# A change to a kernel

A Trainium2 kernel in raw Bass. Each change is traced through the code before it is run; then its result is given, and at the end why.

## The inputs

From the reference program:

~~~python
D_MODEL = 2048
BATCH = 1
SEQ = 256
DEPTH = 1
DEC_BATCH = 8
DEC_SEQ = 1
PAST_LEN = 2048
PAGE_SIZE = 128
CONV_WIDTH = D_MODEL // 2
RET_WIDTH = D_MODEL - CONV_WIDTH
RET_HEADS = 8
RET_HEAD_DIM = RET_WIDTH // RET_HEADS
CONV_K = 3
RET_CHUNK = 128
ROPE_BASE = 10000.0
IN_WIDTH = 3 * CONV_WIDTH + 4 * RET_WIDTH
PEER_HEADS = 8
PEER_NKEYS = 128
PEER_N = PEER_NKEYS * PEER_NKEYS
PEER_QDIM = 256
PEER_HALF = PEER_QDIM // 2
PEER_TOPK = 16
PEER_TOKEN_BLOCK = 128
EPS = 1e-6
GN_EPS = 1e-5
kernel_name = "hymba_conv_retention_peer_step"
_drawn_inputs = setup_inputs
def setup_inputs(seed: int = 0) -> dict:
    key = jax.random.key(seed)
    ks = jax.random.split(key, 16)
    f32 = jnp.float32
    nrm = lambda k, s, sc: jax.random.normal(k, s, f32) * sc
    return {
        'x_prompt': nrm(ks[0], (BATCH, SEQ, D_MODEL), 1.0),
        'x_sample': nrm(ks[1], (DEC_BATCH, DEC_SEQ, D_MODEL), 1.0),
        'state_conv': nrm(ks[2], (DEPTH, DEC_BATCH, CONV_K - 1, CONV_WIDTH), 1.0),
        'state_ret': nrm(ks[3], (DEPTH, DEC_BATCH, RET_HEADS, RET_HEAD_DIM, RET_HEAD_DIM), 1.0),
        'norm_mix_g': 1.0 + nrm(ks[4], (DEPTH, D_MODEL), 0.02),
        'w_in': nrm(ks[5], (DEPTH, D_MODEL, IN_WIDTH), D_MODEL ** -0.5),
        'conv_w': nrm(ks[6], (DEPTH, CONV_K, CONV_WIDTH), CONV_K ** -0.5),
        'ret_gn_g': 1.0 + nrm(ks[7], (DEPTH, RET_WIDTH), 0.02),
        'ret_gn_b': nrm(ks[8], (DEPTH, RET_WIDTH), 0.02),
        'w_out': nrm(ks[9], (DEPTH, D_MODEL, D_MODEL), D_MODEL ** -0.5),
        'norm_ffn_g': 1.0 + nrm(ks[10], (DEPTH, D_MODEL), 0.02),
        'peer_w_q': nrm(ks[11], (DEPTH, D_MODEL, PEER_HEADS * PEER_QDIM), D_MODEL ** -0.5),
        'peer_sub_keys': nrm(ks[12], (DEPTH, PEER_HEADS, 2, PEER_NKEYS, PEER_HALF), PEER_HALF ** -0.5),
        'peer_u': nrm(ks[13], (DEPTH, PEER_N, D_MODEL), D_MODEL ** -0.5),
        'peer_v': nrm(ks[14], (DEPTH, PEER_N, D_MODEL), PEER_HEADS ** -0.5),
        'norm_final_g': 1.0 + nrm(ks[15], (D_MODEL,), 0.02),
    }
def setup_inputs(seed=0):
    import zlib
    import numpy as np
    out = dict(_drawn_inputs(seed))
    spreads = {}
    factors = {'ret_gn_g': 11.877, 'ret_gn_b': 12.096, 'norm_final_g': 20.664, 'norm_ffn_g': 12.939}
    for name, (base, spread) in spreads.items():
        noise = np.random.default_rng([zlib.crc32(name.encode()), seed]).standard_normal(out[name].shape)
        drawn = base * np.exp(spread * noise) if base else spread * noise
        out[name] = __import__('jax').numpy.asarray(drawn.astype(out[name].dtype))
    for name, factor in factors.items():
        out[name] = (out[name] * factor).astype(out[name].dtype)
    return out
~~~

## The kernel

This version passes the check below. Parts that the changes do not touch are left out, as marked.

~~~python
from contextlib import ExitStack, contextmanager
import numpy as np
import concourse.bass as bass
from concourse import mybir
F32 = mybir.dt.float32
F32R = mybir.dt.float32r
U32 = mybir.dt.uint32
BF16 = mybir.dt.bfloat16
ALU = mybir.AluOpType
ACT = mybir.ActivationFunctionType
AX = mybir.AxisListType
P = 128
D = 2048
NPROMPT, NSAMPLE = 256, 8
T = NPROMPT + NSAMPLE
CH = D // P
HEADS = 8
HD = 128
PAST = 2048
NK, TOPK = 128, 16
SETS = 2 * HEADS
PICKS = HEADS * TOPK
EPS, GN_EPS = 1e-6, 1e-5
HALF = 8
HCOLS = HALF * P
RING = 4
BANKS = 4
GROUP = 8
GROUPS = NK // GROUP
QUARTER = 32
GQ = QUARTER // GROUP
QUARTERS = NK // QUARTER
# ... lines 33 to 40 stand in the diff
W_Q = W_OUT + T_OUT
W_U0 = W_Q + T_Q
W_MAIN = W_U0 + GROUP
# ... lines 44 to 52 stand in the diff
ROW_STARTS = [sum(ROW_LENGTHS[:a]) for a in range(TOPK)]
TOK = ((0, 128), (128, 128), (256, 8))
ROWS = ((P, slice(0, 2)), (NSAMPLE, slice(2, 3)))
CHUNK_ORDER = [HEADS * part + h for h in range(HEADS) for part in (5, 4, 3, 6)] + \
              [HEADS * part + j for j in range(HEADS) for part in (2, 1, 0)]
CONSTS = {}
def layout_consts():
    at = 0
# ... lines 61 to 72 left out
        at, n = CONSTS[name]
# ... lines 74 to 77 left out
    half = HD // 2
# ... lines 79 to 101 left out
        self.eng, self.sem, self.base, self.k = eng, sem, 0, 0
    def did(self, ins):
        ins.then_inc(self.sem, 1)
        self.k += 1
    def wait(self):
        self.eng.wait_ge(self.sem, self.base + self.k)
    @contextmanager
    def fori(self, lo, hi, per):
        base, k = self.base, self.k
        with self.eng.Fori(lo, hi) as i:
            self.base, self.k = base + k + (i - lo) * per, 0
            yield i
            assert self.k == per, f"{self.k} chained instructions in the loop's body, not {per}"
        self.base, self.k = base, k + (hi - lo) * per
def build(nc, halves, xT, conv_state, ret_state, norm_mix, conv_w, gn_g, gn_b, norm_ffn, keysT, norm_fin,
          consts, out_yT, out_conv, out_pret, out_sret):
    with ExitStack() as ctx:
        def sb(name, shape, dt=F32, scope=ctx):
            return scope.enter_context(nc.sbuf_tensor(name, shape, dt))
        def sem(name):
            return ctx.enter_context(nc.semaphore(name))
        raw = sb("raw", [P, RING, HALF, P])
        whi = sb("whi", [P, RING, HALF, P], F32R)
        wlo = sb("wlo", [P, RING, HALF, P], F32R)
        xhi = sb("xhi", [P, CH, T], F32R)
        xlo = sb("xlo", [P, CH, T], F32R)
# ... lines 128 to 137 left out
        pair = sb("pair", [P, 2, T])
# ... lines 139 to 166 left out
        us = sb("us", [P, 3, NSAMPLE], F32, mix)
        sconv = sb("sconv", [P, HEADS, 2, NSAMPLE], F32, mix)
# ... lines 169 to 176 stand in the diff
        gated1 = sb("gated1", [P, 2, PARTS, GB, QUARTER], BF16)
        onehot2 = sb("onehot2", [P, 2, GB, P], BF16)
        def carver(region):
            at = [0]
            def carve(*shape):
                n = int(np.prod(shape))
                at[0] += n
                assert at[0] <= QUARTER * T
                names = " ".join("abcd"[:len(shape)])
# ... lines 186 to 192 stand in the diff
        sc2 = carve(2, NK)
        best4 = carve(2, 4, TOPK)
        idx4 = carve(2, 4, TOPK).bitcast(U32)
        sval = carve(2, HEADS, 2, TOPK)
        sidx = carve(2, HEADS, 2, TOPK)
        cand1 = carve(2, NCAND)
        cand2 = carve(2, NCAND)
        pval = carve(2, TOPK)
        ppos = carve(2, TOPK).bitcast(U32)
        idle = carve(1)
        rows_sb = carve(2, TOPK)
        samp = carve(HEADS, 2, NK)
        packed = carve(2, NK)
# ... lines 206 to 212 stand in the diff
        marks = carve(SETS * TOPK * TOPK // 2).bitcast(BF16)
        marked = carve(SETS * TOPK * TOPK // 2).bitcast(BF16)
        twin = carve(SETS * TOPK).bitcast(BF16).rearrange("p (m d) -> p m d", d=2)
        row_of = carve(SETS, TOPK)
        keys1 = carve(SETS * TOPK // 2).bitcast(BF16)
        keys2 = carve(SETS * TOPK // 2).bitcast(BF16)
# ... lines 219 to 228 left out
        pickv, pick1, pick2 = (picks[:, n] for n in range(3))
        pgate = carve(3, HEADS, TOPK)
# ... lines 231 to 233 left out
        bank = [ctx.enter_context(nc.psum_tensor(f"bank{b}", [P, 512], F32)) for b in range(8)]
        ones, ident, iota = (keep[:, CONSTS[n][0]:sum(CONSTS[n])] for n in ("ones", "ident", "iota"))
# ... lines 236 to 238 left out
        raw_full = [sem(f"raw_full{s}") for s in range(RING)]
        hi_done = sem("hi_done")
        lo_done = sem("lo_done")
        half_used = sem("half_used")
        bank_free = [sem(f"bank_free{b}") for b in range(BANKS)]
# ... lines 244 to 270 left out
        q_ready = sem("q_ready")
        sc_done = sem("sc_done")
        sc_ready = sem("sc_ready")
        top_done = sem("top_done")
# ... lines 275 to 277 left out
        gate_shift = sem("gate_shift")
        gate_exp = sem("gate_exp")
        picks_ready = sem("picks_ready")
        picks_turned = sem("picks_turned")
# ... lines 282 to 287 stand in the diff
        conv_stored = sem("conv_stored")
        dve_step = sem("dve_step")
        block = ctx.enter_context(nc.Block())
        def steps_of(h):
            if not isinstance(h, int):
                return True, True, True
# ... lines 294 to 299 stand in the diff
            for c in range(4):
# ... lines 301 to 310 stand in the diff
            sp.wait_ge(stored, 4 * 16)
            sp.wait_ge(conv_stored, 16)
            sp.wait_ge(st_stored, 32 * HEADS)
# ... lines 314 to 349 left out
        def _(act):
# ... lines 351 to 356 left out
            def ahead(r, k):
                hi_half(r, 2 * k + 2)
                hi_half(r, 2 * k + 3)
# ... lines 360 to 440 left out
            def scores_out(j, b):
# ... lines 442 to 445 left out
                nc.scalar.copy(samp_sets[0:NSAMPLE, bass.ds(j, 1)],
                               bank[4 + b][0:NSAMPLE, 2 * NK:3 * NK].unsqueeze(1)).then_inc(sc_ready, 1)
            r0 = W_Q // 2
            act.wait_ge(keys_in, 32)
            def query_tiles(i):
                for k in range(4):
                    ahead(r0 + i * 2, k)
                    tile_done(r0 + i * 2, k)
                    first = isinstance(i, int) and i == 0
                    if not (first and k < 2):
                        act.wait_ge(sc_done, i * 4 + k - 1)
                    nc.scalar.copy(qs[:, k % 2], bank[k][:, 0:T]).then_inc(q_ready, 1)
                    if not (first and k == 0):
                        scores_out(i * 4 + k - 1, (k - 1) % 2)
            query_tiles(0)
# ... lines 461 to 506 stand in the diff
        def _(pe):
            def half(r, off, out, mh, ml, start, stop, waits=()):
                s = off % RING
                pe.wait_ge(lo_done, RING * r + off + 1)
                for c in range(HALF):
                    for sem_, need in (waits[c] if c in waits else ()):
                        pe.wait_ge(sem_, need)
                    nc.tensor.matmul(out, whi[:, s, c], mh[c], start=start and c == 0, stop=False)
                    nc.tensor.matmul(out, whi[:, s, c], ml[c], start=False, stop=False)
                    mm = nc.tensor.matmul(out, wlo[:, s, c], mh[c], start=False, stop=stop and c == HALF - 1)
                mm.then_inc(half_used, 1)
# ... lines 518 to 521 left out
            def tile(r, k, o4, off, hi_, lo_, waits=({}, {}), between=None):
                out_free(o4, off)
                b = bank[off % BANKS][:, 0:T]
                half(r, 2 * k, b, [hi_[:, c, :] for c in range(HALF)], [lo_[:, c, :] for c in range(HALF)],
                     True, False, waits[0])
                if between:
                    between()
                half(r, 2 * k + 1, b, [hi_[:, HALF + c, :] for c in range(HALF)],
                     [lo_[:, HALF + c, :] for c in range(HALF)], False, True, waits[1])
# ... lines 531 to 627 left out
            def query_tiles(i):
                first = isinstance(i, int) and i == 0
                for k in range(4):
                    w = norm_waits(CH // 2) if first and k == 0 else ({}, {})
                    if first:
                        pe.wait_ge(x1_ready, CH - BANKS + k + 1)
                    else:
                        pe.wait_ge(q_ready, i * 4 + k - 3)
# ... lines 636 to 643 left out
                    half(r, 2 * k + 1, b, [xhi[:, HALF + c, :] for c in range(HALF)],
                         [xlo[:, HALF + c, :] for c in range(HALF)], False, True, w[1])
            query_tiles(0)
# ... lines 647 to 667 stand in the diff
                    pe.wait_ge(gb_out, n - 1)
                for t in range(GB):
                    o = bank[4 + e][:, t * QUARTER:(t + 1) * QUARTER]
                    for part in range(PARTS):
# ... lines 672 to 714 stand in the diff
            v = nc.vector
            ch = Chain(dve, dve_step)
            def lo_half(r, off):
                s = off % RING
                dve.wait_ge(hi_done, RING * r + off + 1)
                v.tensor_tensor(wlo[:, s], raw[:, s], whi[:, s].bitcast(F32), ALU.subtract).then_inc(lo_done, 1)
            def ahead(r, k):
                lo_half(r, 2 * k + 2)
                lo_half(r, 2 * k + 3)
            def tile_done(r, k):
                dve.wait_ge(half_used, RING * r + 2 * k + 2)
# ... lines 726 to 856 left out
            with ch.fori(0, HEADS // 4, 4 * 7) as i:
                r, o4 = W_CONV // 2 + i * 6, W_CONV // BANKS + i * 3
                for j in range(4):
# ... lines 860 to 887 left out
                    ch.wait()
                    v.tensor_tensor(yv[:], yv[:], bank[bb][:, 0:T], ALU.mult).then_inc(bank_free[bb], 1)
                    dve.wait_ge(bank_free[bb], o4 + (3 * j + 2) // BANKS + 1)
                    split_y(HEADS + c)
            with dve.Fori(0, CH // 4) as i:
                for k in range(4):
# ... lines 894 to 897 left out
                    v.tensor_tensor(c, bank[k][:, 0:T].unsqueeze(1), c, ALU.add).then_inc(x1_ready, 1)
            mean_square(1.0 / D, EPS, bank[7][:, 0:T], [(sq_used, 2 * CH)])
            reciprocal_root(HEADS + 2)
            normalise(1)
# ... lines 902 to 908 stand in the diff
                ch.did(last)
                hold()
                for t in every:
# ... lines 912 to 917 stand in the diff
                ch.did(last)
                hold()
# ... lines 920 to 933 stand in the diff
                for t in range(2):
# ... lines 935 to 937 left out
                    last = v.tensor_copy(sidx[:, t, heads], i4)
# ... lines 939 to 946 left out
                        keep_sets(i - 1)
# ... lines 948 to 957 stand in the diff
                for a0, na, nb in RECTS:
                    shape = middle + [na, nb]
                    k = len(middle)
                    place = (slice(None),) * k
                    o = out[place + (slice(at, at + na * nb),)]
                    o = o.rearrange("p (a b) -> p a b", a=na) if k == 1 else o.rearrange("p h (a b) -> p h a b", a=na)
                    last = v.tensor_tensor(o, first[place + (slice(a0, a0 + na),)].unsqueeze(k + 1).to_broadcast(shape),
                                           second[place + (slice(0, nb),)].unsqueeze(k).to_broadcast(shape), ALU.add)
                    at += na * nb
                return last
            def compare(n, m, with_, op):
                shape = [n, m * TOPK, TOPK // 2, 2]
                return v.tensor_tensor(marks[0:n, 0:m * TOPK * TOPK].rearrange("p (q a d) -> p q a d", a=TOPK // 2, d=2),
# ... lines 971 to 984 stand in the diff
                    return x.rearrange("p m k -> p (m k)").unsqueeze(2).to_broadcast([n, m * TOPK, 2])
                v.tensor_copy(lists(keys1)[:, :, 0:1], ids1[:, :, 0:1])
                v.tensor_tensor(lists(keys1)[:, :, 1:], ids1[:, :, 1:], ids1[:, :, :TOPK - 1], ALU.subtract)
                v.tensor_copy(lists(keys2), ids2)
                ch.did(v.tensor_copy(twin[0:n, 0:m * TOPK], pairs(places)))
# ... lines 990 to 1040 stand in the diff
                nt = t.stop - t.start
# ... lines 1042 to 1050 stand in the diff
            ch.did(last)
            ch.wait()
            for n, t in ROWS:
                last = v.reciprocal(precip[0:n, t], ptotal[0:n, t])
            ch.did(last)
            ch.wait()
            for n, t in ROWS:
                nt = t.stop - t.start
                last = v.tensor_tensor(pgate[0:n, t], pexp[0:n, t],
                                       precip[0:n, t].unsqueeze(3).to_broadcast([n, nt, HEADS, TOPK]), ALU.mult)
            last.then_inc(picks_ready, 1)
            dve.wait_ge(picks_turned, 1)
            def twice(x):
                return x.unsqueeze(2).to_broadcast([P, T, 2])
            v.tensor_copy(i1T[:], twice(bank[4][:, 0:T]))
            v.tensor_copy(i2T[:], twice(bank[5][:, 0:T]))
            ch.did(v.tensor_copy(gate_parts[:, 0], twice(bank[6][:, 0:T])))
            ch.wait()
            ch.did(v.tensor_tensor(gate_rest[:, 0], bank[6][:, 0:T], gate_parts[:, 0, :, 0], ALU.subtract))
            ch.wait()
            ch.did(v.tensor_copy(gate_parts[:, 1], twice(gate_rest[:, 0])))
            ch.wait()
            ch.did(v.tensor_tensor(gate_parts[:, 2], twice(gate_rest[:, 0]), gate_parts[:, 1], ALU.subtract))
            ch.wait()
            def batch_in(q, n, b, e):
                first = isinstance(n, int) and n == 0
                if not (isinstance(n, int) and n < 2):
                    dve.wait_ge(gb_used, n - 1)
# ... lines 1079 to 1087 left out
                ch.wait()
                shape = [P, GB, QUARTER // 2, 2]
                for part in range(PARTS):
                    last = v.tensor_tensor(gated1[:, e, part].rearrange("p t (a d) -> p t a d", d=2),
                                           onehot1[:].rearrange("p t (a d) -> p t a d", d=2),
# ... lines 1093 to 1119 stand in the diff
                v.tensor_tensor(acc[:, j, :], bank[off % BANKS][:, 0:T], acc[:, j, :], ALU.add)\
                    .then_inc(bank_free[off % BANKS], 1)
# ... lines 1122 to 1151 stand in the diff
                for j in (2 * k, 2 * k + 1):
                    add_out(r, k, j, j)
            mean_square(1.0 / D, EPS, bank[7][:, 0:T], [(sq_used, 3 * CH)])
            reciprocal_root(HEADS + 3)
            for b in range(4):
                for c in range(4 * b, 4 * b + 4):
                    last = v.scalar_tensor_tensor(out=acc[:, c, :], in0=acc[:, c, :], scalar=gains[:, 2, c:c + 1],
                                                  in1=rstd, op0=ALU.mult, op1=ALU.mult)
                last.then_inc(y_out, 1)
# ... lines 1161 to 1174 left out
    halves = np.empty((2 * TILES, P, HALF, P), f)
# ... lines 1176 to 1184 left out
        at = W_MAIN + g * TILES_ROUND
# ... lines 1186 to 1219 left out
~~~

## The check

Each version is built for the chip and then run in the instruction-level simulator with its race detector on. The run must end, and the outputs must be finite and agree with the reference within bounds. A version can fail by a data race, a semaphore race, a deadlock, NaN or inf, wrong values, a read of memory that it has not written, or a refusal by the build. The simulator fills memory that was never written with NaN and refuses most reads of bytes that still belong to an earlier tile. The race detector takes semaphore waits and drains, with what follows from them, as order. Queue order serves between TensorE's matmuls and transposes, except in the row-tile case below; on another engine it does not order a compute instruction's write after an earlier compute instruction's read, whatever the distance. It also counts as data races, when nothing orders them, two engines on one PSUM bank and 32-partition quadrant, reads included; two matmuls from different row tiles of one tiling mode into one bank and quadrant; and two Pool instructions in which different Q7 cores both read or both write the same 16 partitions, the cores being counted from each operand's start partition. A wait on an engine's compute instruction covers its earlier compute instructions. Most reads of SBUF or PSUM bytes last written under another tensor's name are refused, padding included.

## Change 1, to the kernel above

~~~diff
--- before.py
+++ after.py
@@ -33,8 +33,10 @@
 GB = 11
 BATCHES = T // GB
 BSLOTS = (1, 4, 6, 9, 12, 14)
+SHORT_SLOTS = (1, 2, 3, 4, 5, 6)
 PARTS = 3
-assert BATCHES == GQ * len(BSLOTS)
+assert BATCHES == GQ * len(BSLOTS) == GQ * len(SHORT_SLOTS)
+LEAD = 2 * GQ
 T_HEADS, T_CONV, T_OUT, T_Q = 4 * HEADS, 3 * HEADS, CH, SETS
 W_CONV = T_HEADS
 W_OUT = W_CONV + T_CONV
@@ -44,9 +46,16 @@
 TILES_ROUND = 2 * GROUP
 TILES = W_MAIN + (GROUPS - 1) * TILES_ROUND + GROUP
 OUTS_ROUND = GROUP + CH
+C_LEAD = W_U0
+C_MAIN = C_LEAD + LEAD * GROUP
+C_TAIL = C_MAIN + LEAD * TILES_ROUND
+assert C_TAIL + (GROUPS - LEAD) * GROUP == TILES
 FREED_U0 = (T_HEADS + T_CONV) // BANKS
-FREED_MAIN = FREED_U0 + GROUP // BANKS
+FREED_MAIN = FREED_U0 + LEAD * GROUP // BANKS
+FREED_TAIL = FREED_MAIN + LEAD * OUTS_ROUND // BANKS
 CONST_LOADS = 8
+EXP_AT = 15
+TURN_AT = 27
 RECTS = ((0, 1, 16), (1, 3, 8), (4, 4, 3), (8, 8, 1))
 NCAND = sum(na * nb for _, na, nb in RECTS)
 ROW_LENGTHS = [nb for _, na, nb in RECTS for _ in range(na)]
@@ -169,8 +178,10 @@
         conv_out = sb("conv_out", [P, HEADS, 2 + 2 * NSAMPLE], F32, mix)
         yv = sb("yv", [P, T], F32, mix)
         mix.close()
-        gates = sb("gates", [P, 2, QUARTER, T])
-        gel = sb("gel", [P, GROUP, T])
+        hid = sb("hid", [P, 2 * QUARTER, T])
+        scope = ExitStack()
+        route_mem = sb("route_mem", [P, QUARTER * T], F32, scope)
+        scope.close()
         wexp_hi = sb("wexp_hi", [P, GROUP, T], F32R)
         wexp_lo = sb("wexp_lo", [P, GROUP, T], F32R)
         onehot1 = sb("onehot1", [P, GB, QUARTER], BF16)
@@ -186,7 +197,7 @@
                 return region[:, at[0] - n:at[0]].rearrange(f"p ({names}) -> p {names}",
                                                             **dict(zip("abcd", shape)))
             return carve
-        carve = carver(gates[:, 1].rearrange("p a t -> p (a t)"))
+        carve = carver(hid[:, QUARTER:2 * QUARTER].rearrange("p a t -> p (a t)"))
         keys_sb = carve(SETS, NK)
         qs = carve(2, T)
         sc = carve(2, 2, NK)
@@ -206,7 +217,7 @@
         packed2 = carve(2, NK)
         pshift = carve(3, HEADS, TOPK)
         pexp = carve(3, HEADS, TOPK)
-        carve = carver(gates[:, 0].rearrange("p a t -> p (a t)"))
+        carve = carver(route_mem[:])
         cand = carve(2, HEADS, NCAND)
         places = carve(2, HEADS, TOPK)
         rows16 = carve(TOPK).bitcast(BF16).rearrange("p (n a) -> p n a", n=2)
@@ -282,6 +293,7 @@
         gb_ready = sem("gb_ready")
         gb_used = sem("gb_used")
         gb_out = sem("gb_out")
+        wh_ready = sem("wh_ready")
         w_ready = sem("w_ready")
         y_out = sem("y_out")
         stored = sem("stored")
@@ -294,6 +306,17 @@
             return h < HEADS, 1 <= h <= HEADS, h >= 2
         def tokens_of(b):
             return bass.ds(b * GB, GB)
+        def slot_of(g, k):
+            return bass.ds((g % LEAD) * GROUP + k, 1)
+        def expanded(buf):
+            if buf is None:
+                return wexp_hi, wexp_lo
+            return xhi[:, buf * GROUP:(buf + 1) * GROUP], xlo[:, buf * GROUP:(buf + 1) * GROUP]
+        def u_tile(g):
+            return W_U0 if isinstance(g, int) and g == 0 else W_MAIN + (g - 1) * TILES_ROUND
+        def v_tile(g):
+            last = isinstance(g, int) and g == GROUPS - 1
+            return W_MAIN + g * TILES_ROUND + (0 if last else GROUP)
         @block.sync
         def _(sp):
             sp.dma_start(keep[:], consts[:, 0:KEEP]).then_inc(keep_in, 16)
@@ -301,10 +324,28 @@
                 sp.dma_start(acc[:, 4 * c:4 * c + 4, :], xT[:, 4 * c:4 * c + 4, :]).then_inc(x_in[c], 16)
             for s in range(RING):
                 sp.dma_start(raw[:, s], halves[s]).then_inc(raw_full[s], 16)
-            with sp.Fori(1, 2 * TILES // RING) as r:
+            def fetch(n, at):
                 for s in range(RING):
-                    sp.wait_ge(lo_done, r * RING + s - (RING - 1))
-                    sp.dma_start(raw[:, s], halves[r * RING + s]).then_inc(raw_full[s], 16)
+                    sp.wait_ge(lo_done, n + s - (RING - 1))
+                    sp.dma_start(raw[:, s], halves[at + s]).then_inc(raw_full[s], 16)
+            turns = 2 * GROUP // RING
+            with sp.Fori(1, 2 * (C_LEAD + GROUP) // RING) as r:
+                fetch(r * RING, r * RING)
+            with sp.Fori(1, LEAD) as g:
+                for i in range(turns):
+                    fetch(2 * (C_LEAD + g * GROUP) + i * RING, 2 * u_tile(g) + i * RING)
+            with sp.Fori(0, LEAD) as g:
+                n = 2 * (C_MAIN + g * TILES_ROUND)
+                for i in range(turns):
+                    fetch(n + i * RING, 2 * u_tile(g + LEAD) + i * RING)
+                for i in range(turns):
+                    fetch(n + 2 * GROUP + i * RING, 2 * v_tile(g) + i * RING)
+            with sp.Fori(LEAD, GROUPS - 1) as g:
+                for i in range(turns):
+                    fetch(2 * (C_TAIL + (g - LEAD) * GROUP) + i * RING, 2 * v_tile(g) + i * RING)
+            g = GROUPS - 1
+            for i in range(turns):
+                fetch(2 * (C_TAIL + (g - LEAD) * GROUP) + i * RING, 2 * v_tile(g) + i * RING)
             for c in range(4):
                 sp.wait_ge(y_out, c + 1)
                 sp.dma_start(out_yT[:, 4 * c:4 * c + 4, :], acc[:, 4 * c:4 * c + 4, :]).then_inc(stored, 16)
@@ -461,46 +502,63 @@
             with act.Fori(1, SETS // 4) as i:
                 query_tiles(i)
             scores_out(SETS - 1, (SETS - 1) % 2)
-            def gelu_out(r, k, w_need):
+            def gelu_out(r, k, g):
                 tile_done(r, k)
-                if w_need is not None:
-                    act.wait_ge(w_ready, w_need)
                 b = k % BANKS
-                nc.scalar.activation(gel[:, k], bank[b][:, 0:T], ACT.Gelu).then_inc(bank_free[b], 1)
-            for k in range(GROUP):
-                ahead(W_U0 // 2, k)
-                gelu_out(W_U0 // 2, k, None)
-            act.wait_ge(gate_shift, 1)
-            nc.scalar.activation(pexp[:, 0:2], pshift[:, 0:2], ACT.Exp)
-            nc.scalar.activation(pexp[0:NSAMPLE, 2], pshift[0:NSAMPLE, 2], ACT.Exp).then_inc(gate_exp, 1)
-            def batch_out(q, n, b, even):
-                act.wait_ge(gb_used, n + 1)
-                src = bank[4 + even][:, 0:GB * QUARTER].rearrange("p (t a) -> p a t", t=GB)
-                nc.scalar.copy(gates[:, q % 2, :, tokens_of(b)], src).then_inc(gb_out, 1)
-            with act.Fori(0, BATCHES // 2) as i:
-                for e in range(2):
-                    batch_out(0, i * 2 + e, i * 2 + e, e)
-            def rounds(q, g, rr, build):
-                r = W_MAIN // 2 + g * (TILES_ROUND // 2)
+                nc.scalar.activation(hid[:, slot_of(g, k)], bank[b][:, 0:T].unsqueeze(1), ACT.Gelu)\
+                    .then_inc(bank_free[b], 1)
+            for g in range(GQ):
+                for k in range(GROUP):
+                    r = (C_LEAD + g * GROUP) // 2
+                    ahead(r, k)
+                    if g * GROUP + k == EXP_AT:
+                        act.wait_ge(gate_shift, 1)
+                        nc.scalar.activation(pexp[:, 0:2], pshift[:, 0:2], ACT.Exp)
+                        nc.scalar.activation(pexp[0:NSAMPLE, 2], pshift[0:NSAMPLE, 2], ACT.Exp).then_inc(gate_exp, 1)
+                    gelu_out(r, k, g)
+            act.wait_ge(picks_turned, 1)
+            with act.Fori(GQ, LEAD) as g:
+                for k in range(GROUP):
+                    r = C_LEAD // 2 + g * (GROUP // 2)
+                    ahead(r, k)
+                    gelu_out(r, k, g)
+            def weigh_hi(g, k, q, freed, buf):
+                if k == 0:
+                    act.wait_ge(half_used, freed)
+                    act.wait_ge(gb_out, (q + 1) * BATCHES)
+                nc.scalar.copy(expanded(buf)[0][:, k:k + 1], hid[:, slot_of(g, k)]).then_inc(wh_ready, 1)
+            def rounds(g, q, after):
+                r = C_MAIN // 2 + g * (TILES_ROUND // 2)
                 for k in range(TILES_ROUND):
                     ahead(r, k)
+                    if k < GROUP:
+                        weigh_hi(g, k, q, RING * r, None)
+                    elif after:
+                        weigh_hi(g + 1, k - GROUP, q + 1, RING * r + 2 * GROUP, 0)
                     if 0 < k <= GROUP:
-                        gelu_out(r, k - 1, g * GROUP + k)
-                    if build and k - 1 in BSLOTS:
-                        slot = BSLOTS.index(k - 1)
-                        b = rr * len(BSLOTS) + slot
-                        batch_out(q + 1, (q + 1) * BATCHES + b, b, slot % 2)
-            with act.Fori(0, QUARTERS - 1) as q:
-                with act.Fori(0, GQ) as rr:
-                    rounds(q, q * GQ + rr, rr, True)
-            with act.Fori(0, GQ - 1) as rr:
-                rounds(QUARTERS - 1, (QUARTERS - 1) * GQ + rr, rr, False)
-            r = W_MAIN // 2 + (GROUPS - 1) * (TILES_ROUND // 2)
+                        act.wait_ge(w_ready, g * GROUP + k)
+                        gelu_out(r, k - 1, g + LEAD)
+            def v_round(g, q, buf):
+                r = C_TAIL // 2 + (g - LEAD) * (GROUP // 2)
+                for k in range(GROUP):
+                    ahead(r, k)
+                    weigh_hi(g + 1, k, q, RING * r, 1 - buf)
+            with act.Fori(0, GQ) as g:
+                rounds(g, 0, False)
+            with act.Fori(GQ, LEAD - 1) as g:
+                rounds(g, 1, False)
+            rounds(LEAD - 1, 1, True)
+            with act.Fori(0, GQ // 2) as i:
+                for e in range(2):
+                    v_round(LEAD + i * 2 + e, 2 + (i if e else 0), e)
+            for g in range(LEAD + GQ, GROUPS - 1):
+                v_round(g, 3, g % 2)
+            r = C_TAIL // 2 + (GROUPS - 1 - LEAD) * (GROUP // 2)
             for c in range(CH):
                 if c % 2 == 0 and c // 2 < GROUP - 1:
                     ahead(r, c // 2)
                 act.wait_ge(bank_free[c % BANKS],
-                            FREED_MAIN + (GROUPS - 1) * (OUTS_ROUND // BANKS) + c // BANKS + 1)
+                            FREED_TAIL + (GROUPS - 1 - LEAD) * (CH // BANKS) + c // BANKS + 1)
                 squares_of(c, 2 * CH + c, acc[:, c, :])
             root(HEADS + 3)
         @block.tensor
@@ -647,21 +705,6 @@
             with pe.Fori(1, SETS // 4) as i:
                 query_tiles(i)
             score(SETS - 1, (SETS - 1) % 2)
-            for k in range(GROUP):
-                if k < BANKS:
-                    pe.wait_ge(q_ready, SETS - BANKS + k + 1)
-                    b = bank[k][:, 0:T]
-                    for s in range(2):
-                        half(W_U0 // 2, 2 * k + s, b, [xhi[:, s * HALF + c, :] for c in range(HALF)],
-                             [xlo[:, s * HALF + c, :] for c in range(HALF)], s == 0, s == 1)
-                else:
-                    tile(W_U0 // 2, k, FREED_U0, k, xhi, xlo)
-            pe.wait_ge(picks_ready, 1)
-            for b, src in ((4, pick1), (5, pick2), (6, pgate)):
-                for t, (t0, n) in enumerate(TOK):
-                    flat = src[:, t].rearrange("p h k -> p (h k)")
-                    mm = nc.tensor.transpose(bank[b][:, t0:t0 + n], flat[0:n], ident[0:n, 0:n])
-            mm.then_inc(picks_turned, 1)
             def batch(n, e):
                 pe.wait_ge(gb_ready, n + 1)
                 if not (isinstance(n, int) and n < 2):
@@ -672,43 +715,82 @@
                         mm = nc.tensor.matmul(o, onehot2[:, e, t], gated1[:, e, part, t],
                                               start=part == 0, stop=part == PARTS - 1)
                 mm.then_inc(gb_used, 1)
-            for n in range(2):
-                batch(n, n)
-            with pe.Fori(1, BATCHES // 2) as i:
-                for e in range(2):
-                    batch(i * 2 + e, e)
-            def v_tiles(r, k0, o4, off0, g, hook):
+            for k in range(GROUP):
+                if k < BANKS:
+                    pe.wait_ge(q_ready, SETS - BANKS + k + 1)
+                    b = bank[k][:, 0:T]
+                    for s in range(2):
+                        half(C_LEAD // 2, 2 * k + s, b, [xhi[:, s * HALF + c, :] for c in range(HALF)],
+                             [xlo[:, s * HALF + c, :] for c in range(HALF)], s == 0, s == 1)
+                else:
+                    tile(C_LEAD // 2, k, FREED_U0, k, xhi, xlo)
+            def lead_tile(g, k):
+                tile(C_LEAD // 2 + g * (GROUP // 2), k, FREED_U0 + g * (GROUP // BANKS), k, xhi, xlo)
+            with pe.Fori(1, TURN_AT // GROUP) as g:
+                for k in range(GROUP):
+                    lead_tile(g, k)
+            for n in range(TURN_AT // GROUP * GROUP, TURN_AT):
+                lead_tile(n // GROUP, n % GROUP)
+            pe.wait_ge(picks_ready, 1)
+            for b, src in ((4, pick1), (5, pick2), (6, pgate)):
+                for t, (t0, n) in enumerate(TOK):
+                    flat = src[:, t].rearrange("p h k -> p (h k)")
+                    mm = nc.tensor.transpose(bank[b][:, t0:t0 + n], flat[0:n], ident[0:n, 0:n])
+            mm.then_inc(picks_turned, 1)
+            for n in range(TURN_AT, QUARTER):
+                lead_tile(n // GROUP, n % GROUP)
+            def lead_group(g, first):
+                for k in range(GROUP):
+                    lead_tile(g, k)
+                    if k in SHORT_SLOTS:
+                        slot = SHORT_SLOTS.index(k)
+                        n = slot if first else (g - GQ) * len(SHORT_SLOTS) + slot
+                        batch(n, slot % 2)
+            lead_group(GQ, True)
+            with pe.Fori(GQ + 1, LEAD) as g:
+                lead_group(g, False)
+            def v_tiles(r, k0, o4, off0, g, buf, hook):
+                w_hi, w_lo = expanded(buf)
                 for k in range(GROUP):
                     for s in range(2):
                         off = off0 + 2 * k + s
                         out_free(o4, off)
                         w = {0: [(w_ready, (g + 1) * GROUP)]} if k == 0 and s == 0 else {}
-                        half(r, 2 * (k0 + k) + s, bank[off % BANKS][:, 0:T], [wexp_hi[:, c] for c in range(GROUP)],
-                             [wexp_lo[:, c] for c in range(GROUP)], True, True, w)
+                        half(r, 2 * (k0 + k) + s, bank[off % BANKS][:, 0:T], [w_hi[:, c] for c in range(GROUP)],
+                             [w_lo[:, c] for c in range(GROUP)], True, True, w)
                     hook(k0 + k)
-            def rounds(q, g, rr, build):
-                r = W_MAIN // 2 + g * (TILES_ROUND // 2)
+            def rounds(g, rr, n0):
+                r = C_MAIN // 2 + g * (TILES_ROUND // 2)
                 o4 = FREED_MAIN + g * (OUTS_ROUND // BANKS)
                 def hook(k):
-                    if build and k in BSLOTS:
+                    if k in BSLOTS:
                         slot = BSLOTS.index(k)
-                        batch((q + 1) * BATCHES + rr * len(BSLOTS) + slot, slot % 2)
+                        batch(n0 + rr * len(BSLOTS) + slot, slot % 2)
                 for k in range(GROUP):
                     tile(r, k, o4, k, xhi, xlo)
                     hook(k)
-                v_tiles(r, GROUP, o4, GROUP, g, hook)
-            with pe.Fori(0, QUARTERS - 1) as q:
-                with pe.Fori(0, GQ) as rr:
-                    rounds(q, q * GQ + rr, rr, True)
-            with pe.Fori(0, GQ - 1) as rr:
-                rounds(QUARTERS - 1, (QUARTERS - 1) * GQ + rr, rr, False)
-            g = GROUPS - 1
+                v_tiles(r, GROUP, o4, GROUP, g, None, hook)
+            def v_round(g, n0, buf, hook=None):
+                def batches(k):
+                    if n0 is not None and k in SHORT_SLOTS:
+                        slot = SHORT_SLOTS.index(k)
+                        batch(n0 + slot, slot % 2)
+                v_tiles(C_TAIL // 2 + (g - LEAD) * (GROUP // 2), 0, FREED_TAIL + (g - LEAD) * (CH // BANKS), 0, g, buf,
+                        hook or batches)
+            with pe.Fori(0, GQ) as g:
+                rounds(g, g, BATCHES)
+            with pe.Fori(GQ, LEAD) as g:
+                rounds(g, g - GQ, 2 * BATCHES)
+            with pe.Fori(0, GQ // 2) as i:
+                for e in range(2):
+                    v_round(LEAD + i * 2 + e, 3 * BATCHES + (i * 2 + e) * len(SHORT_SLOTS), e)
+            for g in range(LEAD + GQ, GROUPS - 1):
+                v_round(g, None, g % 2)
             def squares_before(k):
                 for c in (2 * k - 2, 2 * k - 1):
                     if c >= 0:
                         add_squares(c, 2 * CH + c)
-            v_tiles(W_MAIN // 2 + g * (TILES_ROUND // 2), 0, FREED_MAIN + g * (OUTS_ROUND // BANKS), 0, g,
-                    squares_before)
+            v_round(GROUPS - 1, None, (GROUPS - 1) % 2, squares_before)
             squares_before(GROUP)
         @block.vector
         def _(dve):
@@ -902,7 +984,15 @@
             def hold():
                 ch.wait()
                 v.memset(idle, 0.0)
-            def top16(vals, idx, src, tmp):
+            paced = [2 * C_LEAD + 2]
+            def pace():
+                n = paced[0]
+                if n < 2 * (C_LEAD + QUARTER) + 2:
+                    lo_half(n // RING, n % RING)
+                    paced[0] = n + 1
+            def no_step():
+                pass
+            def top16(vals, idx, src, tmp, step=no_step):
                 every = range(len(src))
                 for t in every:
                     last = v.max(vals[t][:, 0:8], src[t])
@@ -912,6 +1002,7 @@
                     v.max_index(idx[t][:, 0:8], vals[t][:, 0:8], src[t])
                     last = v.match_replace(tmp[t], vals[t][:, 0:8], src[t], -3.0e38)
                 ch.did(last)
+                step()
                 hold()
                 for t in every:
                     last = v.max(vals[t][:, 8:16], tmp[t])
@@ -920,14 +1011,14 @@
                 for t in every:
                     last = v.max_index(idx[t][:, 8:16], vals[t][:, 8:16], tmp[t])
                 return last
-            def top_set(j, b, k):
+            def top_set(j, b, k, step=no_step):
                 dve.wait_ge(sc_ready, j + 1)
                 if not (isinstance(j, int) and j == 0):
                     dve.wait_ge(top_done, j)
                 ch.wait()
                 v.memset(idle, 0.0)
                 top16([best4[:, t, k] for t in range(2)], [idx4[:, t, k] for t in range(2)],
-                      [sc[:, b, t] for t in range(2)], [sc2[:, t] for t in range(2)]).then_inc(top_done, 1)
+                      [sc[:, b, t] for t in range(2)], [sc2[:, t] for t in range(2)], step).then_inc(top_done, 1)
             def keep_sets(i):
                 dve.wait_ge(top_done, i * 4 + 4)
                 heads = bass.ds(i * 2, 2)
@@ -948,10 +1039,11 @@
             query_tiles(0)
             with ch.fori(1, SETS // 4, 4 * 3 + 1) as i:
                 query_tiles(i)
-            ahead(W_U0 // 2, 0)
-            top_set(SETS - 1, 1, 3)
+            pace()
+            top_set(SETS - 1, 1, 3, pace)
             keep_sets(SETS // 4 - 1)
             ch.wait()
+            pace()
             def sums(out, lists, middle):
                 first, second = lists
                 at = 0
@@ -971,14 +1063,15 @@
                                        twin[0:n, 0:m * TOPK].unsqueeze(2).to_broadcast(shape),
                                        with_[0:n].rearrange("p (a d) -> p a d", d=2).unsqueeze(1).to_broadcast(shape),
                                        op)
-            def marked_sum(out, n, m, values):
+            def marked_sum(out, n, m, values, step):
                 def view(x):
                     return x[0:n, 0:m * TOPK * TOPK].rearrange("p (m k a) -> p m k a", k=TOPK, a=TOPK)
                 ch.did(v.tensor_tensor(view(marked), view(marks), values.to_broadcast([n, m, TOPK, TOPK]), ALU.mult))
+                step()
                 ch.wait()
                 ch.did(v.tensor_reduce(out, view(marked), AX.X, ALU.add))
                 ch.wait()
-            def decode(n, m, places, ids1, ids2, out1, out2):
+            def decode(n, m, places, ids1, ids2, out1, out2, step=no_step):
                 def lists(x):
                     return x[0:n, 0:m * TOPK].rearrange("p (m a) -> p m a", a=TOPK)
                 def pairs(x):
@@ -990,51 +1083,56 @@
                 ch.wait()
                 ch.did(compare(n, m, rows16[:, 0], ALU.is_ge))
                 ch.wait()
-                marked_sum(out1, n, m, lists(keys1).unsqueeze(2))
-                marked_sum(row_of[0:n, 0:m], n, m, rows16[0:n, 1].unsqueeze(1).unsqueeze(1))
+                marked_sum(out1, n, m, lists(keys1).unsqueeze(2), step)
+                marked_sum(row_of[0:n, 0:m], n, m, rows16[0:n, 1].unsqueeze(1).unsqueeze(1), step)
+                step()
                 ch.did(v.tensor_tensor(twin[0:n, 0:m * TOPK], pairs(places), pairs(row_of[0:n, 0:m]), ALU.subtract))
                 ch.wait()
                 ch.did(compare(n, m, iota16[:, 0:TOPK], ALU.is_equal))
                 ch.wait()
-                marked_sum(out2, n, m, lists(keys2).unsqueeze(2))
+                marked_sum(out2, n, m, lists(keys2).unsqueeze(2), step)
             dve.wait_ge(keys_in, 32)
             v.tensor_copy(iota16[:], iota)
             ch.did(v.tensor_copy(rows16, rows_sb))
+            for t in range(2):
+                last = sums(cand[:, t], (sval[:, t, :, 0], sval[:, t, :, 1]), [P, HEADS])
+            ch.did(last)
+            def route(h):
+                sel = slice(h, h + 1)
+                ch.wait()
+                ch.did(v.tensor_copy(cand1.unsqueeze(2), cand[:, :, sel]))
+                hold()
+                ch.did(top16([pval[:, t] for t in range(2)], [ppos[:, t] for t in range(2)],
+                             [cand1[:, t] for t in range(2)], [cand2[:, t] for t in range(2)], pace))
+                ch.wait()
+                v.tensor_copy(pickv[:, 0:2, sel], pval.unsqueeze(2))
+                ch.did(v.tensor_copy(places[:, :, sel], ppos.unsqueeze(2)))
+            for h in range(2):
+                pace()
+                route(h)
+            pace()
             n = HEADS * NSAMPLE
             dve.wait_ge(packed_in, 16 * HEADS)
             last = top16([pkval[0:n, c] for c in range(2)], [pkidx[0:n, c] for c in range(2)],
-                         [packed[0:n, c] for c in range(2)], [packed2[0:n, c] for c in range(2)])
+                         [packed[0:n, c] for c in range(2)], [packed2[0:n, c] for c in range(2)], pace)
             ch.did(last)
             ch.wait()
             ch.did(v.tensor_copy(pkids[0:n, :, 0], pkidx[0:n]))
             ch.did(sums(pkcand[0:n], (pkval[0:n, 0], pkval[0:n, 1]), [n]))
+            pace()
             hold()
             ch.did(top16([pkbest[0:n]], [pkpos[0:n]], [pkcand[0:n]], [pkcand2[0:n]]))
+            pace()
             ch.wait()
             ch.did(v.tensor_copy(pkplaces[0:n, 0], pkpos[0:n]))
             ch.wait()
             decode(n, 1, pkplaces[0:n], pkids[0:n, 0], pkids[0:n, 1], pkpicks[0:n, 1:2], pkpicks[0:n, 2:3])
             v.memset(idle, 0.0).then_inc(packed_done, 1)
-            for t in range(2):
-                last = sums(cand[:, t], (sval[:, t, :, 0], sval[:, t, :, 1]), [P, HEADS])
-            ch.did(last)
-            def route(i, e):
-                h = bass.ds(i * 2 + e, 1)
-                ch.wait()
-                ch.did(v.tensor_copy(cand1.unsqueeze(2), cand[:, :, h]))
-                hold()
-                ch.did(top16([pval[:, t] for t in range(2)], [ppos[:, t] for t in range(2)],
-                             [cand1[:, t] for t in range(2)], [cand2[:, t] for t in range(2)]))
-                ch.wait()
-                v.tensor_copy(pickv[:, 0:2, h], pval.unsqueeze(2))
-                ch.did(v.tensor_copy(places[:, :, h], ppos.unsqueeze(2)))
-            ahead(W_U0 // 2, 1)
-            route(0, 0)
-            route(0, 1)
-            with ch.fori(1, HEADS // 2, 2 * 6) as i:
-                for e in range(2):
-                    ahead(W_U0 // 2 + i, e)
-                    route(i, e)
+            pace()
+            for h in range(2, HEADS):
+                pace()
+                route(h)
+            pace()
             ch.wait()
             dve.wait_ge(unpacked_in, 16 * HEADS)
             for n, t in ROWS:
@@ -1042,9 +1140,16 @@
                 last = v.tensor_tensor(pshift[0:n, t], pickv[0:n, t],
                                        pickv[0:n, t, :, 0:1].to_broadcast([n, nt, HEADS, TOPK]), ALU.subtract)
             last.then_inc(gate_shift, 1)
-            def all_heads(x):
-                return x.rearrange("p t h k -> p (t h) k")
-            decode(P, SETS, all_heads(places), all_heads(sidx[:, :, :, 0]), all_heads(sidx[:, :, :, 1]), all_heads(pick1[:, 0:2]), all_heads(pick2[:, 0:2]))
+            assert paced[0] <= 2 * (C_LEAD + EXP_AT) + 4
+            pace()
+            def some_heads(x, i):
+                return x.rearrange("p t h k -> p (t h) k")[:, 4 * i:4 * i + 4]
+            for i in range(SETS // 4):
+                decode(P, 4, some_heads(places, i), some_heads(sidx[:, :, :, 0], i), some_heads(sidx[:, :, :, 1], i),
+                       some_heads(pick1[:, 0:2], i), some_heads(pick2[:, 0:2], i), pace)
+                pace()
+            while paced[0] < 2 * (C_LEAD + EXP_AT) + 2:
+                pace()
             dve.wait_ge(gate_exp, 1)
             for n, t in ROWS:
                 last = v.tensor_reduce(ptotal[0:n, t], pexp[0:n, t], AX.X, ALU.add)
@@ -1093,27 +1198,32 @@
                                            gate_parts[:, part, tokens_of(b)].unsqueeze(2).to_broadcast(shape),
                                            ALU.mult)
                 last.then_inc(gb_ready, 1)
-            for n in range(2):
-                batch_in(0, n, n, n)
-            with ch.fori(1, BATCHES // 2, 2) as i:
-                for e in range(2):
-                    batch_in(0, i * 2 + e, i * 2 + e, e)
-            for b in range(BANKS):
-                dve.wait_ge(bank_free[b], FREED_MAIN)
-            def weigh(q, g, rr, r, k):
-                o4 = FREED_MAIN + (g - 1) * (OUTS_ROUND // BANKS)
-                if k == 0:
-                    dve.wait_ge(half_used, RING * r)
-                    dve.wait_ge(gb_out, (q + 1) * BATCHES)
-                dve.wait_ge(bank_free[k % BANKS], o4 + k // BANKS + 1)
-                if k > 1:
-                    dve.wait_ge(w_ready, g * GROUP + k - 1)
-                gate = gates[:, bass.ds(q % 2, 1), bass.ds(rr * GROUP + k, 1), :].rearrange("p a b t -> p (a b t)")
-                ch.did(v.tensor_tensor(pair[:, k % 2], gel[:, k], gate, ALU.mult))
-                ch.wait()
-                ch.did(v.tensor_copy(wexp_hi[:, k], pair[:, k % 2]))
-                ch.wait()
-                v.tensor_tensor(wexp_lo[:, k], pair[:, k % 2], wexp_hi[:, k].bitcast(F32), ALU.subtract)\
+            def batch_gate(q, n, b, e):
+                dve.wait_ge(gb_used, n + 1)
+                here = hid[:, bass.ds((q % 2) * QUARTER, QUARTER), tokens_of(b)]
+                v.tensor_tensor(here, bank[4 + e][:, 0:GB * QUARTER].rearrange("p (t a) -> p a t", t=GB), here,
+                                ALU.mult).then_inc(gb_out, 1)
+            def batches_at(k, slots, q, rr):
+                for step, do in ((k + 1, batch_in), (k - 1, batch_gate)):
+                    if step in slots:
+                        slot = slots.index(step)
+                        b = rr * len(slots) + slot
+                        do(q, q * BATCHES + b, b, slot % 2)
+            def hidden(freed):
+                for b in range(BANKS):
+                    dve.wait_ge(bank_free[b], freed)
+            while paced[0] < 2 * (C_LEAD + QUARTER) + 2:
+                pace()
+            for g in range(GQ):
+                for k in range(GROUP):
+                    ahead(C_LEAD // 2 + (GQ + g) * (GROUP // 2), k)
+                    if g == 0 and k == SHORT_SLOTS[0] + 1:
+                        hidden(FREED_U0 + QUARTER // BANKS)
+                    batches_at(k, SHORT_SLOTS, 0, g)
+            def weigh_lo(g, k, buf):
+                dve.wait_ge(wh_ready, g * GROUP + k + 1)
+                hi, lo = expanded(buf)
+                v.tensor_tensor(lo[:, k:k + 1], hid[:, slot_of(g, k)], hi[:, k:k + 1].bitcast(F32), ALU.subtract)\
                     .then_inc(w_ready, 1)
             def add_out(r, k, off, j):
                 dve.wait_ge(half_used, RING * r + 2 * k + j % 2 + 1)
@@ -1122,30 +1232,47 @@
             def add_tile(r, k):
                 for j in (2 * (k - GROUP), 2 * (k - GROUP) + 1):
                     add_out(r, k, GROUP + j, j)
-            def rounds(q, g, rr, build):
-                r = W_MAIN // 2 + g * (TILES_ROUND // 2)
+            def add_pair(r, k):
+                for j in (2 * k, 2 * k + 1):
+                    add_out(r, k, j, j)
+            def rounds(g, q, rr, after):
+                r = C_MAIN // 2 + g * (TILES_ROUND // 2)
                 for k in range(TILES_ROUND):
                     ahead(r, k)
                     if k < GROUP:
-                        weigh(q, g, rr, r, k)
-                    elif k > GROUP:
-                        add_tile(r, k - 1)
-                    if build and k + 1 in BSLOTS:
-                        slot = BSLOTS.index(k + 1)
-                        b = rr * len(BSLOTS) + slot
-                        batch_in(q + 1, (q + 1) * BATCHES + b, b, slot % 2)
+                        weigh_lo(g, k, None)
+                    else:
+                        if after:
+                            weigh_lo(g + 1, k - GROUP, 0)
+                        if k > GROUP:
+                            add_tile(r, k - 1)
+                    batches_at(k, BSLOTS, q + 1, rr)
                 add_tile(r, TILES_ROUND - 1)
-            per_round = 2 * GROUP + len(BSLOTS)
-            with ch.fori(0, QUARTERS - 1, GQ * per_round) as q:
-                with ch.fori(0, GQ, per_round) as rr:
-                    rounds(q, q * GQ + rr, rr, True)
-            q = QUARTERS - 1
-            with ch.fori(0, GQ - 1, 2 * GROUP) as rr:
-                rounds(q, q * GQ + rr, rr, False)
-            g = GROUPS - 1
-            r = W_MAIN // 2 + g * (TILES_ROUND // 2)
-            for k in range(GROUP):
-                weigh(q, g, GQ - 1, r, k)
+            def v_round(g, q, rr, buf):
+                r = C_TAIL // 2 + (g - LEAD) * (GROUP // 2)
+                for k in range(GROUP):
+                    ahead(r, k)
+                    weigh_lo(g + 1, k, 1 - buf)
+                    if k:
+                        add_pair(r, k - 1)
+                    if q is not None:
+                        batches_at(k, SHORT_SLOTS, q + 1, rr)
+                add_pair(r, GROUP - 1)
+            per_round = len(BSLOTS)
+            hidden(FREED_MAIN)
+            with ch.fori(0, GQ, per_round) as g:
+                rounds(g, 0, g, False)
+            hidden(FREED_MAIN + GQ * OUTS_ROUND // BANKS)
+            with ch.fori(GQ, LEAD - 1, per_round) as g:
+                rounds(g, 1, g - GQ, False)
+            rounds(LEAD - 1, 1, GQ - 1, True)
+            hidden(FREED_TAIL)
+            with ch.fori(0, GQ // 2, 2 * len(SHORT_SLOTS)) as i:
+                for e in range(2):
+                    v_round(LEAD + i * 2 + e, 2, i * 2 + e, e)
+            for g in range(LEAD + GQ, GROUPS - 1):
+                v_round(g, None, None, g % 2)
+            r = C_TAIL // 2 + (GROUPS - 1 - LEAD) * (GROUP // 2)
             for k in range(GROUP):
                 if k < GROUP - 1:
                     ahead(r, k)
~~~

### Trace

1. The hunks, in order.
- Constants: `SHORT_SLOTS` 1..6, `LEAD` = 8, `C_LEAD` = `W_U0` = 32+24+16+16 = 88, `C_MAIN` = 152, `C_TAIL` = 280, `TILES` = 96+240+8 = 344. `FREED_U0` = 14, `FREED_MAIN` = 30, `FREED_TAIL` = 78, `EXP_AT` 15, `TURN_AT` 27.
- `gates` and `gel` become `hid` [P,64,T] plus `route_mem`, whose scope closes at once.
- First carver moves to `hid[:, 32:64]`, second to `route_mem`.
- New semaphore `wh_ready`; helpers `slot_of`, `expanded` (halves of `xhi`/`xlo`), `u_tile`, `v_tile`.
- Sync: fetch order rewritten.
- ScalarE: gelu into `hid`, Exp at tile 15, `weigh_hi`; `batch_out` removed.
- TensorE: 64 lead tiles, transposes into banks 4 to 6 before tile 27, batches on banks 4 and 5.
- VectorE: `pace()`, decode in four parts, `batch_gate`, `weigh_lo`, `hidden`.

2. Asserts and fetches. 280 + 8·8 = 344 = `TILES`; 24 = 4·6. The fetch counter n runs on: 4..191, then 192..303, 304..559, 560..687 = 2·344 halves. `v_tile(15)` = 96+240 = 336, and `u_tile(15)` = 96+14·16 = 320. In the loop `g` from 8 to 14, `v_tile` adds `GROUP`, as the layout needs. The sequence is gap-free.

3. Allocation. `hid` takes 64·264·4 = 67584 B, the size of the old `gates`. `route_mem` takes 32·264·4 = 33792 B and is freed by `scope.close()`. The tensors allocated next are `wexp_hi` 8448 B, `wexp_lo` 8448 B, `onehot1` 704 B, `gated1` 2·3·11·32·2 = 4224 B, `onehot2` 2·11·128·2 = 5632 B: 27456 B, which can lie inside the freed range. The peak grows by 33792 − 8448 − 27456 = −2112 B after counting the removed `gel`; old 67584+8448+27456 = 103488, new 67584+33792 = 101376. Space does not grow. The aliasing needs ordering: does anything use both names at once?

4. Users of `route_mem`. The printed carves are `cand`, `places`, `rows16`, `marks`, `marked`, `twin`, `row_of`, `keys1`, `keys2`, `pickv/pick1/pick2`, `pgate`. Lines 128 to 137, 219 to 228 and 231 to 233 are left out, and with them the homes of `i1T`, `i2T`, `gate_parts`, `gate_rest`, `iota16`. In floats: `cand` 2·8·60 = 960, `places` 256, `rows16` 16, `marks` 2048, `marked` 2048, `twin` 256, `row_of` 256, keys 256: 6096 floats, 24384 B. `NCAND` = 16+24+12+8 = 60. What is carved later starts at byte 24384 or beyond, while `onehot2` would span 21824..27456. The picks and `pgate` are last read by the transposes (`picks_turned`), and `batch_in` writes after `dve.wait_ge(picks_turned, 1)`. In the old code this carver was `gates[:, 0]`, overwritten by `batch_out(0, ...)` while later batches ran, and `gates[:, 1]` was overwritten for q = 1, so tensors read through all batches lie in neither carve if the old version passed. Earlier VectorE readers of `marks` and `twin` are closed by `ch.wait()` in `marked_sum` and later chain waits. `wexp_hi` is first written after `gb_out` ≥ 24. The aliasing is ordered on the printed lines.

5. `hid` upper half against the first carver. Slots 32..63 are written by gelu from g = 4, behind `act.wait_ge(picks_turned, 1)`. This follows `picks_ready`, after all VectorE routing reads of `sidx`, `pexp`, and TensorE's scores. Slots 0..31 hold no carve. Closed by that wait.

6. Pacing counts. `paced` starts at 178, limit 242; tile n needs halves 176+2n, 177+2n. Before `gate_shift`: 3 paces, then 2·2 for two routes, 1, 1 in `top16`, 3 more (two around the second `top16`, one after `packed_done`), 6·2, 1: 3+4+1+1+3+12+1 = 25, so `paced` = 203 ≤ 210. ScalarE issues `ahead(r, 15)` (halves 208, 209) before waiting on `gate_shift`, so halves up to 202 are not blocked. After: 1 + 4·(4+1) = 21, `paced` = 224, so halves up to 223 are paced before `dve.wait_ge(gate_exp, 1)`.

7. Does half 223 depend on anything VectorE has not done? `lo_half(223)` waits `hi_done` ≥ 224, issued at ScalarE's `ahead` for tile 22, after Exp at tile 15, which needs only `gate_shift`. ScalarE's gelu of tile 21 needs halves up to 219 used, already paced. TensorE blocks on `picks_ready` only at tile 27 (half 230). No cycle.

8. After `picks_ready`, VectorE waits `picks_turned` ≥ 1. TensorE issues the transposes after lead tiles up to n = 26, whose halves are 176+52 = 228 and 229; `half` waits `lo_done` ≥ 230. Between the decode loop and `dve.wait_ge(picks_turned, 1)` the only pacing is `while paced[0] < 2 * (C_LEAD + EXP_AT) + 2`, i.e. < 208, which runs zero times. The next pacing loop stands after `batches_at`, past the wait. So the count of step 6 decides and is redone.

9. Recount. `pace()` before `top_set`: 1; step in its `top16`: 2; after `keep_sets`: 3. Routes 0, 1: pace plus step each: 7. `pace()`: 8. Packed `top16` step: 9. `pace()` after sums: 10. Second `top16` has no step; `pace()` after it: 11. The packed `decode` has no step. `pace()` after `packed_done`: 12. Six routes: 24. `pace()`: 25. After the assert: 26. Each `decode`: three `marked_sum` steps plus one `step()`, plus `pace()`: 5, four times: 46. `paced` = 224, `lo_done` reaches 224. Lines 939 to 946, inside `query_tiles`, are left out; they issue halves up to 177 in keeping with the start at 178, and the old `ahead(W_U0 // 2, 0)` covered 178, 179, which confirms it. Lines 1042 to 1050 appear in the diff, where after the `gate_exp` wait no pace is shown. With `lo_done` = 224, TensorE finishes tile 23 (halves 222, 223) and waits at tile 24 for `lo_done` ≥ 225. It never reaches the transposes, and VectorE waits on `picks_turned` for ever: a cycle on every schedule.

10. Anything earlier? In `marked_sum`, `step()` sits between `ch.did` and `ch.wait()`, and the wait still covers the multiply. In `top16`, `step()` precedes `hold()`. `sums` reads `sval` after `ch.wait()`. `route(0)` begins with `ch.wait()`, covering `rows16`. The decode parts rewrite `keys1`, `twin` after the last `marked_sum`'s `ch.wait()`. The packed `top16` follows `ch.did` copies on other buffers. `hid[:, slot_of(g, k)]` with an integer `bass.ds` and an unsqueezed PSUM source has matching shape [P,1,T]. Tile 4 onward waits `out_free(14, k)` against gelu's `bank_free`, as before.

11. Later places, briefly. ScalarE's `copy` into the F32R `wexp_hi` or `xhi` resembles `hi_half`, whose lines are left out; the Trainium skill does not say more. `weigh_hi` for buffer 0 waits `half_used` ≥ 4r+16, after the last U tile. These are not reached.

12. Weighing. The certain fault is the cycle of step 9: six halves (224..229) are missing before `dve.wait_ge(picks_turned, 1)`. No earlier race was found on the printed lines, and a build refusal is possible but not shown. The forecast is a deadlock.

Verdict before the run: it deadlocks (chance of passing: 5 in 100).

### Result

The version deadlocked.

~~~text
DeadlockException: Deadlock detected!
simulate(): machine quiescent with 47 timeline(s) still parked — deadlock:
  core 0 I-15832: parked on SemWait { wait: SyncWait { sync_type: semaphore, id: 151, ant_name: Some("picks_turned"), wait_mode: sem_ge_imm, wait_value: Some(1), wait_reg: None }, receive_overhead_ns: 7 }
  core 0 I-1807: parked on SemWait { wait: SyncWait { sync_type: semaphore, id: 106, ant_name: Some("half_used"), wait_mode: sem_ge_imm, wait_value: Some(226), wait_reg: None }, receive_overhead_ns: 8 }
  core 0 I-18835: parked on SemWait { wait: SyncWait { sync_type: semaphore, id: 96, ant_name: Some("barrier_Pool_Activation_PE_DVE_SP_gather"), wait_mode: sem_ge_imm, wait_value: Some(4), wait_reg: None }, receive_overhead_ns: 8 }
  core 0 I-18847: parked on SemWait { wait: SyncWait { sync_type: semaphore, id: 105, ant_name: Some("lo_done"), wait_mode: sem_ge_reg, wait_value: None, wait_reg: Some("SP_tmp_161") }, receive_overhead_ns: 0 }
[cut]
~~~

## Trying a fix

Step 9 holds: VectorE parks on `picks_turned` ≥ 1 and ScalarE's `half_used` ≥ 226 is tile 24; the print is cut. Halves 224 to 229 are missing. Two later cycles share the slip: `gb_out` 72 is awaited at 69, and 96 at 90, before the batches that supply them.

~~~diff
--- before.py
+++ after.py
@@ -539,9 +539,13 @@
                         act.wait_ge(w_ready, g * GROUP + k)
                         gelu_out(r, k - 1, g + LEAD)
-            def v_round(g, q, buf):
+            def v_round(g, q, buf, late=False):
                 r = C_TAIL // 2 + (g - LEAD) * (GROUP // 2)
                 for k in range(GROUP):
                     ahead(r, k)
-                    weigh_hi(g + 1, k, q, RING * r, 1 - buf)
+                    if not late:
+                        weigh_hi(g + 1, k, q, RING * r, 1 - buf)
+                if late:
+                    for k in range(GROUP):
+                        weigh_hi(g + 1, k, q, RING * r, 1 - buf)
             with act.Fori(0, GQ) as g:
                 rounds(g, 0, False)
@@ -551,5 +555,5 @@
             with act.Fori(0, GQ // 2) as i:
                 for e in range(2):
-                    v_round(LEAD + i * 2 + e, 2 + (i if e else 0), e)
+                    v_round(LEAD + i * 2 + e, 2 + (i if e else 0), e, e == 1)
             for g in range(LEAD + GQ, GROUPS - 1):
                 v_round(g, 3, g % 2)
@@ -760,11 +764,11 @@
                              [w_lo[:, c] for c in range(GROUP)], True, True, w)
                     hook(k0 + k)
-            def rounds(g, rr, n0):
+            def rounds(g, rr, n0, slots=BSLOTS):
                 r = C_MAIN // 2 + g * (TILES_ROUND // 2)
                 o4 = FREED_MAIN + g * (OUTS_ROUND // BANKS)
                 def hook(k):
-                    if k in BSLOTS:
-                        slot = BSLOTS.index(k)
-                        batch(n0 + rr * len(BSLOTS) + slot, slot % 2)
+                    if k in slots:
+                        slot = slots.index(k)
+                        batch(n0 + rr * len(slots) + slot, slot % 2)
                 for k in range(GROUP):
                     tile(r, k, o4, k, xhi, xlo)
@@ -780,6 +784,7 @@
             with pe.Fori(0, GQ) as g:
                 rounds(g, g, BATCHES)
-            with pe.Fori(GQ, LEAD) as g:
+            with pe.Fori(GQ, LEAD - 1) as g:
                 rounds(g, g - GQ, 2 * BATCHES)
+            rounds(LEAD - 1, GQ - 1, 2 * BATCHES, SHORT_SLOTS)
             with pe.Fori(0, GQ // 2) as i:
                 for e in range(2):
@@ -1149,5 +1154,5 @@
                        some_heads(pick1[:, 0:2], i), some_heads(pick2[:, 0:2], i), pace)
                 pace()
-            while paced[0] < 2 * (C_LEAD + EXP_AT) + 2:
+            while paced[0] < 2 * (C_LEAD + TURN_AT):
                 pace()
             dve.wait_ge(gate_exp, 1)
@@ -1247,5 +1252,5 @@
                         if k > GROUP:
                             add_tile(r, k - 1)
-                    batches_at(k, BSLOTS, q + 1, rr)
+                    batches_at(k, SHORT_SLOTS if after else BSLOTS, q + 1, rr)
                 add_tile(r, TILES_ROUND - 1)
             def v_round(g, q, rr, buf):
@@ -1253,9 +1258,13 @@
                 for k in range(GROUP):
                     ahead(r, k)
-                    weigh_lo(g + 1, k, 1 - buf)
+                    if q is None or buf == 0:
+                        weigh_lo(g + 1, k, 1 - buf)
                     if k:
                         add_pair(r, k - 1)
                     if q is not None:
                         batches_at(k, SHORT_SLOTS, q + 1, rr)
+                if q is not None and buf == 1:
+                    for k in range(GROUP):
+                        weigh_lo(g + 1, k, 1 - buf)
                 add_pair(r, GROUP - 1)
             per_round = len(BSLOTS)
~~~

Pacing to 230 needs ScalarE only through `ahead` of tile 25, so the transposes become reachable. Round 7 takes `SHORT_SLOTS`, giving `gb_out` 72 by k = 7; odd tail rounds below 12 weigh after their batches, so 96 arrives first. Semaphore totals, chain counts and allocation stay unchanged. Left-out lines, the memory shared with `route_mem` and races never reached before remain the risk. Chance of passing: 70 in 100.

The patched version passed the check.

The run confirms all the hunks together; the patched version was not run on a chip. The patch cures the fault. No run tested the `SHORT_SLOTS` and late-weighing hunks alone, so the two later cycles rest on the printed code. Round 9 weighs late although it needs only the 72 already reached, which gives up the interleaving of `weigh_hi` and `weigh_lo` with its tiles; peeling round 11 would keep it.

## Why change 1 failed

The rule comes from the code: `half` starts only after `pe.wait_ge(lo_done, RING * r + off + 1)`, and only VectorE's `lo_half` raises `lo_done`. So VectorE has to issue every half that TensorE needs ahead of the transposes before it waits for them.

In the original kernel the transposes followed only eight tiles, ending on half 191, and the `ahead` calls around `route` had reached half 193.

A chip would hang too (not run): the Trainium skill, "Debugging Trainium Hangs", names unsatisfiable semaphore waits as a cause.

The trace in hindsight. Steps 8 and 9 decided it, and both hold.

Step 4 is false for one tensor: "The picks and `pgate` are last read by the transposes". Only `pick1`, `pick2` and `pgate` are transposed; the last printed read of `pickv` is the subtract into `pshift`.

Step 4 also rested on left-out carve lines and on the old version passing. Step 9 inferred from left-out lines that halves up to 177 were issued, and step 11 leaned on the unprinted `hi_half`.

The build refusal left open in step 12 did not occur for the patched version. Step 11 checked `weigh_hi` against `half_used` but not against `gb_out`. By the printed order, VectorE in round 7 waits in `weigh_lo(g + 1, k - GROUP, 0)` at k = 8 with three of that round's six gates still to come. In round 11 it waits at k = 0 with all six to come. The first run stopped before either place.

To carry over. When a change moves a signal later in one engine's stream and another engine both feeds that stream and waits for the signal, count the feeder's increments issued before its wait and compare them with the largest value the stream needs before it signals. Repeat the count for every wait that the change adds, the ones behind the first hang included.
